# FFN causal convolution: state columns and tail columns moved from the vector engine to the scalar engine, ahead of the first tap

A Trainium2 kernel in raw Bass, reviewed for correctness before it was run.

## The reference

~~~python
import math
import jax, jax.numpy as jnp
from jax import lax
import numpy as np
D_MODEL = 1024
BATCH = 1
SEQ = 1024
DEPTH = 2
DEC_BATCH = 1
DEC_SEQ = 64
PAST_LEN = 512
CHUNK = 64
QBLK = 128
N_A = DEPTH // 2
N_B = DEPTH - N_A
H_A = 8
DK_A = 64
DV_A = 2 * DK_A
QA = H_A * 2 * DK_A
H_B = 16
KV_B = 4
G_B = H_B // KV_B
DH_B = 64
D_FF = 2816
CONV_W = 3
PLE_DIM = 256
N_BUCKETS = 32
MAX_DIST = 128
EPS = 1e-6
NEG = -1e30
kernel_name = "yoco_diffattn_fox_stream_step"
def rmsnorm(x, g):
    x32 = x.astype(jnp.float32)
    y = x32 * lax.rsqrt(jnp.mean(x32 * x32, axis=-1, keepdims=True) + EPS)
    return (y * g.astype(jnp.float32)).astype(x.dtype)
def t5_bucket(rel):
    half = N_BUCKETS // 2
    max_exact = half // 2
    ret = jnp.where(rel > 0, half, 0)
    n = jnp.abs(rel)
    nf = jnp.maximum(n, 1).astype(jnp.float32)
    large = max_exact + (jnp.log(nf / max_exact) / math.log(MAX_DIST / max_exact)
                         * (half - max_exact)).astype(jnp.int32)
    large = jnp.minimum(large, half - 1)
    return ret + jnp.where(n < max_exact, n, large)
def t5_bias(qpos, kpos, table):
    b = t5_bucket(kpos[None, :] - qpos[:, None])
    return jnp.take(table, b, axis=0).astype(jnp.float32).transpose(2, 0, 1)
def _diff_attend(q, k, v, lam, qpos, kpos, table):
    B, H, Q, _ = q.shape
    K = k.shape[2]
    q2 = q.reshape(B, H, Q, 2, DK_A)
    k2 = k.reshape(B, H, K, 2, DK_A)
    s = jnp.einsum('bhqmd,bhkmd->mbhqk', q2, k2).astype(jnp.float32) * (DK_A ** -0.5)
    s = s + t5_bias(qpos, kpos, table)[None, None]
    mask = (kpos[None, :] // CHUNK) <= (qpos[:, None] // CHUNK)
    s = jnp.where(mask, s, NEG)
    p = jax.nn.softmax(s, axis=-1)
    a = p[0] - lam * p[1]
    return jnp.einsum('bhqk,bhkd->bhqd', a.astype(v.dtype), v)
def diff_attn(h, w_qkv, lam_qk, subln, w_o, table, lam_init, past_k, past_v):
    B, T, _ = h.shape
    qkv = h @ w_qkv
    q, k, v = jnp.split(qkv, [QA, 2 * QA], axis=-1)
    q = q.reshape(B, T, H_A, 2 * DK_A).transpose(0, 2, 1, 3)
    k = k.reshape(B, T, H_A, 2 * DK_A).transpose(0, 2, 1, 3)
    v = v.reshape(B, T, H_A, DV_A).transpose(0, 2, 1, 3)
    l = lam_qk.astype(jnp.float32)
    lam = jnp.exp(jnp.sum(l[0] * l[1])) - jnp.exp(jnp.sum(l[2] * l[3])) + lam_init
    if past_k is None:
        nb = T // QBLK
        qb = q.reshape(B, H_A, nb, QBLK, 2 * DK_A).transpose(2, 0, 1, 3, 4)
        kpos = jnp.arange(T)
        def block(args):
            qi, bi = args
            return _diff_attend(qi, k, v, lam, bi * QBLK + jnp.arange(QBLK), kpos, table)
        o = lax.map(block, (qb, jnp.arange(nb)))
        o = o.transpose(1, 2, 0, 3, 4).reshape(B, H_A, T, DV_A)
    else:
        P = past_k.shape[2]
        k_all = jnp.concatenate([past_k.astype(k.dtype), k], axis=2)
        v_all = jnp.concatenate([past_v.astype(v.dtype), v], axis=2)
        o = _diff_attend(q, k_all, v_all, lam, P + jnp.arange(T), jnp.arange(P + T), table)
    o = rmsnorm(o, subln) * (1.0 - lam_init)
    y = o.transpose(0, 2, 1, 3).reshape(B, T, H_A * DV_A) @ w_o
    return y, k, v
def shared_kv(x, kv_norm, w_kvf, b_f):
    B, T, _ = x.shape
    z = rmsnorm(x, kv_norm) @ w_kvf
    k, v, f = jnp.split(z, [KV_B * DH_B, 2 * KV_B * DH_B], axis=-1)
    k = k.reshape(B, T, KV_B, DH_B).transpose(0, 2, 1, 3)
    v = v.reshape(B, T, KV_B, DH_B).transpose(0, 2, 1, 3)
    logf = jax.nn.log_sigmoid((f + b_f).astype(jnp.float32)).transpose(0, 2, 1)
    return k, v, logf
def _fox_attend(q, k, v, cq, ck, qpos, kpos):
    s = jnp.einsum('bngqd,bnkd->bngqk', q, k).astype(jnp.float32) * (DH_B ** -0.5)
    s = s + cq[..., :, None] - ck[..., None, :]
    s = jnp.where(kpos[None, :] <= qpos[:, None], s, NEG)
    p = jax.nn.softmax(s, axis=-1)
    return jnp.einsum('bngqk,bnkd->bngqd', p.astype(v.dtype), v)
def fox_attn(h, w_q, w_o, k, v, logf, blocked):
    B, T, _ = h.shape
    L = k.shape[2]
    q = (h @ w_q).reshape(B, T, KV_B, G_B, DH_B).transpose(0, 2, 3, 1, 4)
    c = jnp.cumsum(logf.astype(jnp.float32), axis=-1).reshape(B, KV_B, G_B, L)
    cq = c[..., L - T:]
    kpos = jnp.arange(L)
    if blocked:
        nb = T // QBLK
        qb = q.reshape(B, KV_B, G_B, nb, QBLK, DH_B).transpose(3, 0, 1, 2, 4, 5)
        cqb = cq.reshape(B, KV_B, G_B, nb, QBLK).transpose(3, 0, 1, 2, 4)
        def block(args):
            qi, ci, bi = args
            return _fox_attend(qi, k, v, ci, c, bi * QBLK + jnp.arange(QBLK), kpos)
        o = lax.map(block, (qb, cqb, jnp.arange(nb)))
        o = o.transpose(1, 2, 3, 0, 4, 5).reshape(B, KV_B, G_B, T, DH_B)
    else:
        o = _fox_attend(q, k, v, cq, c, (L - T) + jnp.arange(T), kpos)
    return o.transpose(0, 3, 1, 2, 4).reshape(B, T, H_B * DH_B) @ w_o
def conv_ffn(h, w_in, conv_w, conv_b, w_out, pad):
    T = h.shape[1]
    u = h @ w_in
    up = jnp.concatenate([pad.astype(u.dtype), u], axis=1)
    c = conv_b + sum(up[:, j:j + T] * conv_w[j] for j in range(CONV_W))
    g, val = jnp.split(c, 2, axis=-1)
    y = (jax.nn.silu(g) * val) @ w_out
    return y, up[:, up.shape[1] - (CONV_W - 1):]
def ple(x, p, g_norm, w_gate, w_proj):
    gate = jax.nn.sigmoid(rmsnorm(x, g_norm) @ w_gate)
    return (p @ w_proj) * gate
def _trunk(x, p, past, w):
    B = x.shape[0]
    new_ak, new_av, new_conv = [], [], []
    kb = vb = lfb = None
    k_all = v_all = lf_all = None
    for i in range(DEPTH):
        h = rmsnorm(x, w['attn_norm'][i])
        if i < N_A:
            pk = None if past is None else past['a_k'][i]
            pv = None if past is None else past['a_v'][i]
            lam_init = 0.8 - 0.6 * math.exp(-0.3 * i)
            y, k, v = diff_attn(h, w['w_qkv_a'][i], w['lambda_qk'][i], w['subln_a'][i],
                                w['w_o_a'][i], w['rel_bias'], lam_init, pk, pv)
            new_ak.append(k)
            new_av.append(v)
        else:
            if kb is None:
                h_kv_src = x_kv = x
                kb, vb, lfb = shared_kv(x_kv, w['kv_norm'], w['w_kvf_b'], w['b_f'])
                if past is None:
                    k_all, v_all, lf_all = kb, vb, lfb
                else:
                    k_all = jnp.concatenate([past['b_k'].astype(kb.dtype), kb], axis=2)
                    v_all = jnp.concatenate([past['b_v'].astype(vb.dtype), vb], axis=2)
                    lf_all = jnp.concatenate([past['b_logf'].astype(jnp.float32), lfb], axis=-1)
            j = i - N_A
            y = fox_attn(h, w['w_q_b'][j], w['w_o_b'][j], k_all, v_all, lf_all, past is None)
        x = x + y
        if past is None:
            pad = jnp.zeros((B, CONV_W - 1, 2 * D_FF), x.dtype)
        else:
            pad = past['conv'][i]
        y, cs = conv_ffn(rmsnorm(x, w['ffn_norm'][i]), w['w_ffn_in'][i], w['ffn_conv_w'][i],
                         w['ffn_conv_b'][i], w['w_ffn_out'][i], pad)
        x = x + y
        new_conv.append(cs)
        x = x + ple(x, p[i], w['ple_norm'][i], w['w_ple_gate'][i], w['w_ple_proj'][i])
    y = rmsnorm(x, w['final_norm'])
    return y, jnp.stack(new_ak), jnp.stack(new_av), kb, vb, lfb, jnp.stack(new_conv)
def setup_inputs(seed: int = 0) -> dict:
    key = jax.random.key(seed)
    ks = jax.random.split(key, 32)
    def nrm(k, shape, scale):
        return jax.random.normal(k, shape, jnp.float32) * scale
    D = D_MODEL
    return {
        'x_prompt': nrm(ks[0], (BATCH, SEQ, D), 1.0),
        'x_sample': nrm(ks[1], (DEC_BATCH, DEC_SEQ, D), 1.0),
        'p_prompt': nrm(ks[2], (DEPTH, BATCH, SEQ, PLE_DIM), 1.0),
        'p_sample': nrm(ks[3], (DEPTH, DEC_BATCH, DEC_SEQ, PLE_DIM), 1.0),
        'cache_a_k': nrm(ks[4], (N_A, DEC_BATCH, H_A, PAST_LEN, 2 * DK_A), 1.0),
        'cache_a_v': nrm(ks[5], (N_A, DEC_BATCH, H_A, PAST_LEN, DV_A), 1.0),
        'cache_b_k': nrm(ks[6], (DEC_BATCH, KV_B, PAST_LEN, DH_B), 1.0),
        'cache_b_v': nrm(ks[7], (DEC_BATCH, KV_B, PAST_LEN, DH_B), 1.0),
        'cache_b_logf': jax.nn.log_sigmoid(nrm(ks[8], (DEC_BATCH, H_B, PAST_LEN), 1.0) + 2.0),
        'state_ffn_conv': nrm(ks[9], (DEPTH, DEC_BATCH, CONV_W - 1, 2 * D_FF), 1.0),
        'attn_norm': 1.0 + nrm(ks[10], (DEPTH, D), 0.01),
        'w_qkv_a': nrm(ks[11], (N_A, D, 3 * QA), D ** -0.5),
        'lambda_qk': nrm(ks[12], (N_A, 4, DK_A), 0.1),
        'subln_a': 1.0 + nrm(ks[13], (N_A, DV_A), 0.01),
        'w_o_a': nrm(ks[14], (N_A, H_A * DV_A, D), (H_A * DV_A) ** -0.5),
        'rel_bias': nrm(ks[15], (N_BUCKETS, H_A), 0.5),
        'kv_norm': 1.0 + nrm(ks[16], (D,), 0.01),
        'w_kvf_b': nrm(ks[17], (D, 2 * KV_B * DH_B + H_B), D ** -0.5),
        'b_f': 2.0 + nrm(ks[18], (H_B,), 0.1),
        'w_q_b': nrm(ks[19], (N_B, D, H_B * DH_B), D ** -0.5),
        'w_o_b': nrm(ks[20], (N_B, H_B * DH_B, D), (H_B * DH_B) ** -0.5),
        'ffn_norm': 1.0 + nrm(ks[21], (DEPTH, D), 0.01),
        'w_ffn_in': nrm(ks[22], (DEPTH, D, 2 * D_FF), D ** -0.5),
        'ffn_conv_w': nrm(ks[23], (DEPTH, CONV_W, 2 * D_FF), CONV_W ** -0.5),
        'ffn_conv_b': nrm(ks[24], (DEPTH, 2 * D_FF), 0.01),
        'w_ffn_out': nrm(ks[25], (DEPTH, D_FF, D), D_FF ** -0.5),
        'ple_norm': 1.0 + nrm(ks[26], (DEPTH, D), 0.01),
        'w_ple_gate': nrm(ks[27], (DEPTH, D, D), D ** -0.5),
        'w_ple_proj': nrm(ks[28], (DEPTH, PLE_DIM, D), PLE_DIM ** -0.5),
        'final_norm': 1.0 + nrm(ks[29], (D,), 0.01),
    }
def reference(x_prompt, x_sample, p_prompt, p_sample, cache_a_k, cache_a_v, cache_b_k,
              cache_b_v, cache_b_logf, state_ffn_conv, attn_norm, w_qkv_a, lambda_qk, subln_a,
              w_o_a, rel_bias, kv_norm, w_kvf_b, b_f, w_q_b, w_o_b, ffn_norm, w_ffn_in,
              ffn_conv_w, ffn_conv_b, w_ffn_out, ple_norm, w_ple_gate, w_ple_proj, final_norm):
    w = dict(attn_norm=attn_norm, w_qkv_a=w_qkv_a, lambda_qk=lambda_qk, subln_a=subln_a,
             w_o_a=w_o_a, rel_bias=rel_bias, kv_norm=kv_norm, w_kvf_b=w_kvf_b, b_f=b_f,
             w_q_b=w_q_b, w_o_b=w_o_b, ffn_norm=ffn_norm, w_ffn_in=w_ffn_in,
             ffn_conv_w=ffn_conv_w, ffn_conv_b=ffn_conv_b, w_ffn_out=w_ffn_out,
             ple_norm=ple_norm, w_ple_gate=w_ple_gate, w_ple_proj=w_ple_proj,
             final_norm=final_norm)
    past = dict(a_k=cache_a_k, a_v=cache_a_v, b_k=cache_b_k, b_v=cache_b_v,
                b_logf=cache_b_logf, conv=state_ffn_conv)
    y_prompt, a_k_p, a_v_p, b_k_p, b_v_p, b_logf_p, conv_p = _trunk(x_prompt, p_prompt, None, w)
    y_sample, a_k_s, a_v_s, b_k_s, b_v_s, b_logf_s, conv_s = _trunk(x_sample, p_sample, past, w)
    return (y_prompt, y_sample, a_k_p, a_v_p, b_k_p, b_v_p, b_logf_p, conv_p,
            a_k_s, a_v_s, b_k_s, b_v_s, b_logf_s, conv_s)
_drawn_inputs = setup_inputs
def setup_inputs(seed=0):
    import zlib
    import numpy as np
    out = dict(_drawn_inputs(seed))
    spreads = {}
    factors = {'cache_b_logf': 28.199,
     'attn_norm': 4.536,
     'subln_a': 7.956,
     'kv_norm': 23.065,
     'ffn_norm': 5.054,
     'ffn_conv_b': 7.19,
     'ple_norm': 64.0,
     'final_norm': 34.438,
     'cache_a_k': 8.0,
     'cache_a_v': 8.0,
     'cache_b_k': 3.498,
     'cache_b_v': 5.118,
     'b_f': 3.295}
    for name, (base, spread) in spreads.items():
        noise = np.random.default_rng([zlib.crc32(name.encode()), seed]).standard_normal(out[name].shape)
        drawn = base * np.exp(spread * noise) if base else spread * noise
        out[name] = __import__('jax').numpy.asarray(drawn.astype(out[name].dtype))
    for name, factor in factors.items():
        out[name] = (out[name] * factor).astype(out[name].dtype)
    return out
~~~

## The kernel before

This version passed the check below.

Parts that the change does not touch are left out, as marked.

~~~python
from contextlib import ExitStack
import numpy as np
import concourse.bass as bass
from concourse import mybir
F32 = mybir.dt.float32
F32R = mybir.dt.float32r
ALU = mybir.AluOpType
ACT = mybir.ActivationFunctionType
AX = mybir.AxisListType
P = 128
D = 1024
KT = D // P
TP, TS = 1024, 64
T = TP + TS
PAST = 512
DFF = 2816
NFF = DFF // P
NU = 2 * NFF
HA, DVA = 8, 128
HB, KVB, DHB = 16, 4, 64
PLE = 256
EPS = 1e-6
NEG = -1e30
LAM_INIT = 0.8 - 0.6
SEGS = [(0, 384), (384, 384), (768, 320)]
BLOCKS = [(128 * b, 128) for b in range(8)] + [(T - 128, 128)]
NK = TP + PAST + TS
RELW = 384
CHUNK = 1024
A_CHUNKS, A_JOBS = 8, 16
PAIRS = NFF - 2
F_ADDS = 6
F_CHUNKS, F_JOBS = 4 + 4 * 5 + 2, 8 + 4 * 5 * 5 + 22
U_KEPT = 12 + 3 * PAIRS
JOB_BANKS = (7, 1, 2, 4, 6, 5, 0, 3)
LAST_BANKS = (7, 4, 6, 5, 3)
P_CHUNKS, P_JOBS = 2 + 8, 22 + 16
KVF = (5, 10)
B_CHUNKS, B_JOBS = 16, 32
# ... lines 40 to 66 left out
ADDS = {"A": 0, "F0": 24, "B": 24 + 24 * F_ADDS, "F1": 48 + 24 * F_ADDS}
GS = {"A": group_starts("A"), "B": group_starts("B")}
NG = {k: v[-1] for k, v in GS.items()}
TILES_A = 72
AT_STEP = (("K", 1), ("Q", 1), ("V", 1), ("K", 2), ("Q", 2), ("V", 2), ("Q", 0), ("K", 0), ("V", 0))
TOKENS = {0: ("V", 0), 1: ("K", 1), 3: ("V", 1), 4: ("K", 2), 5: ("C", 0), 6: ("V", 2), 8: ("K", 0)}
# ... lines 73 to 103 left out
TURNED_A = turn_order_a()
SLOT_A = {turn: i for i, turn in enumerate(TURNED_A)}
KV_TURNS, T_KVF = [0, 4, 8, 11], 14
UNITS, TILES_B = 8, 72
EARLY_CHUNKS, EARLY_K = 2, 6
EARLY_FILL = ((0, 0, 0, 3, 0), (0, 0, 0, 2, 1), (0, 2, 2, 2, 0), (0, 1, 3, 2, 0), (1, 1, 0, 1, 0),
# ... lines 110 to 135 left out
def program(nc, x_prompt, x_sample, p_prompt, p_sample, cache_a_k, cache_a_v, cache_b_k, cache_b_v,
# ... lines 137 to 142 left out
    with ctx:
# ... lines 144 to 283 left out
        ps = ctx.enter_context(nc.psum_tensor("ps", [P, 8, 512], F32))
        psf = ps[:, :, :].rearrange("p a b -> p (a b)")
        rel_dram = nc.dram_tensor("rel_rows_dram", [P, 8, RELW], F32, kind="Internal")
        oah_dram = nc.dram_tensor("out_a_high_dram", [P, KT, T], F32, kind="Internal").ap()
        oal_dram = nc.dram_tensor("out_a_low_dram", [P, KT, T], F32, kind="Internal").ap()
        kh_dram = nc.dram_tensor("keys_high_dram", [2 * P, NK], F32, kind="Internal").ap()
        kl_dram = nc.dram_tensor("keys_low_dram", [2 * P, NK], F32, kind="Internal").ap()
        ch_dram = nc.dram_tensor("gates_high_dram", [16, NK], F32, kind="Internal").ap()
        cl_dram = nc.dram_tensor("gates_low_dram", [16, NK], F32, kind="Internal").ap()
        ff_dram = nc.dram_tensor("ff_dram", [P, NFF, T], F32, kind="Internal").ap()
        t4h_dram = nc.dram_tensor("t4_high_dram", [P, 2, 384], F32, kind="Internal").ap()
        t4l_dram = nc.dram_tensor("t4_low_dram", [P, 2, 384], F32, kind="Internal").ap()
        oh_dram = nc.dram_tensor("out_high_dram", [P, KT, T], F32, kind="Internal").ap()
        ol_dram = nc.dram_tensor("out_low_dram", [P, KT, T], F32, kind="Internal").ap()
        def sem(name):
            return ctx.enter_context(nc.semaphore(name))
# ... lines 300 to 371 left out
        G_ATTN, G_FFN, G_PLE, G_KV, G_FIN = 0, 16, 32, 48, 56
        NORMS = [G_ATTN, G_FFN, G_PLE, None, G_FFN + 8, G_PLE + 8, G_FIN]
# ... lines 374 to 379 left out
        TB, FB, HB, VB = len(TURNED_A) + T_KVF, T_KVF, 8 * NG["A"], 8 * NG["A"]
# ... lines 381 to 388 left out
        def _(sp):
# ... lines 390 to 506 left out
            def ffn(l):
# ... lines 508 to 576 left out
                for j in range(1, 6):
                    if j < 5:
                        sp.wait_ge(ff_low, f0 + 4 * j)
                        if j == 4:
                            sp.wait_ge(ff_stored, FF_STORED + 16 * (f0 + NFF))
                        load_tiles(j + 1)
                    for h in range(4 if j < 5 else 2):
# ... lines 584 to 692 left out
        def _(pool):
# ... lines 694 to 719 left out
            def weigh(c, gain):
# ... lines 721 to 724 left out
                pool.tensor_tensor(rows, rows, gains[:, gain:gain + KT].unsqueeze(2).broadcast_to([P, KT, P]),
                                   ALU.mult).then_inc(w_gained, 1)
                pool.wait_ge(w_gained, c - at["K"][0] + 1)
            def splits(first, end, ffn=None):
# ... lines 729 to 743 left out
            def pair_weights(l, n):
                c0, m = at[f"F{l}"][0], PAIRS * l + n
                S = slots[l]
# ... lines 747 to 894 left out
            def scale(n):
                w, c = width_b(n), 2 * (n % 4)
                pool.wait_ge(rz_done, 72 + n + 1)
                for m, scaled in enumerate((scaled0, scaled1)):
                    probs = p_b[n % 3][m][:, 0:w]
                    pool.tensor_tensor(probs, probs, rz[:, c + m:c + m + 1].broadcast_to([P, w]), ALU.mult).then_inc(scaled, 1)
            split_values(0)
            for s in range(3):
# ... lines 903 to 940 left out
        def _(pe):
# ... lines 942 to 945 left out
            def column_jobs(c, i, per, before=None, first_h=None, segments=(0, 1, 2), first_k=0):
# ... lines 947 to 949 left out
                for s in segments:
# ... lines 951 to 959 left out
                    m.then_inc(gemm_done if s < 2 else chunk_done, 1)
            def row_jobs(c, i, per, hi, lo, freed, jobs_before, always=False, ready=None, banks=4):
                for half in range(2):
                    slot = (c + half) % 2
# ... lines 964 to 1239 left out
            def ffn(l):
# ... lines 1241 to 1244 left out
                S = slots[l]
                def first_up(c):
# ... lines 1247 to 1257 left out
                    for q in (2, 3):
                        column_jobs(c + q, 0, 0, lambda s, q=q: pe.wait_ge(u_kept, u0 + ((1, 2, 5)[s] if q == 2 else 7 + s)))
                def product(bank, name, hi, lo, start):
                    for k in range(4):
# ... lines 1262 to 1264 left out
                def pair(n):
                    m, kept = PAIRS * l + n, u0 + 12 + 3 * (n - 1)
                    pe.wait_ge(blk_split, BLK_SPLIT + 7 * m + 1)
                    pe.wait_ge(u_kept, kept + 2 if n else u0 + 10)
                    product(0, "A11", h_first[:, :, 0:384], l_first[:, :, 0:384], True).then_inc(part_done, 1)
                    if n:
                        pe.wait_ge(u_kept, kept + 3)
                    product(5, "A11", h_first[:, :, 768:T], l_first[:, :, 768:T], True).then_inc(blk_done, 1)
                    pe.wait_ge(blk_split, BLK_SPLIT + 7 * m + 2)
                    if n:
                        pe.wait_ge(sums_made, SUMS_MADE + 6 * (m - 1) + 3)
                    else:
                        pe.wait_ge(u_kept, u0 + 12)
                        pe.wait_ge(comb_low, COMB_LOW + 16 * l + 14)
                    product(2, "S3", t_hi[2], t_lo[2], True).then_inc(blk_done, 1)
# ... lines 1280 to 1290 left out
                    if n:
                        pe.wait_ge(sums_made, SUMS_MADE + 6 * (m - 1) + 6)
                    product(3, "S1", t_hi[0], t_lo[0], True).then_inc(blk_done, 1)
                    pe.wait_ge(sums_made, SUMS_MADE + 6 * m + 1)
                    pe.wait_ge(p1_kept, P1_KEPT + m + 1)
                    product(0, "A12", h_second[:, :, 0:384], l_second[:, :, 0:384], False).then_inc(part_done, 1)
                    product(5, "A12", h_second[:, :, 768:T], l_second[:, :, 768:T], False).then_inc(blk_done, 1)
                    pe.wait_ge(blk_split, BLK_SPLIT + 7 * m + 7)
                    pe.wait_ge(sums_made, SUMS_MADE + 6 * m + 5)
                    product(3, "S4", h_second[:, :, 384:768], l_second[:, :, 384:768], False).then_inc(blk_done, 1)
                def down(j):
                    b, tiles, wide = j % 2, 4 if j < 5 else 2, 2 if j < 5 else 4
                    for job in range(24):
# ... lines 1304 to 1309 left out
                        J = 24 * j + job
# ... lines 1311 to 1313 left out
                        else:
# ... lines 1315 to 1317 left out
                            elif J == 1:
                                pe.wait_ge(sums_made, SUMS_MADE + 6 * PAIRS * (l + 1) - 1)
                            elif J == 4:
                                pe.wait_ge(u_kept, u0 + U_KEPT - 2)
                            elif J == 5:
                                pe.wait_ge(u_kept, u0 + U_KEPT)
                            elif J == 7:
                                pe.wait_ge(sums_made, SUMS_MADE + 6 * PAIRS * (l + 1))
                        for k in range(tiles):
                            cc = 128 * wide * k + 128 * n
                            if job == 0:
                                pe.wait_ge(ff_low, NFF * l + 4 * j + k + 1)
                            m = three(ps[:, bank, 0:w], w_hi[c % 2][:, cc:cc + 128], w_lo[c % 2][:, cc:cc + 128],
                                      h_hi[:, 4 * b + k, a:a + w], h_lo[:, 4 * b + k, a:a + w], k == 0, k == tiles - 1)
# ... lines 1332 to 1335 left out
                for j in range(6):
                    down(j)
                pe.wait_ge(tail_set, 2 * NU * (l + 1))
                pe.wait_ge(u_kept, U_KEPT * (l + 1))
                for kind in range(2):
                    pe.transpose(ps[0:88, kind, 0:P], tail[:, 88 * kind:88 * kind + 88], ident[:, :]).then_inc(tail_turned, 1)
            def ple(l):
                c0 = at[f"P{l}"][0]
# ... lines 1344 to 1384 left out
            FILL = ((0, 0, 0, 3, 0), (0, 0, 0, 2, 1), (0, 1, 1, 0, 0), (0, 0, 3, 0, 0), (1, 1, 0, 1, 0),
# ... lines 1386 to 1456 left out
        def _(act):
# ... lines 1458 to 1662 left out
            def ffn(l):
                c0, g0 = at[f"F{l}"]
                u0, f0 = NU * l, NFF * l
                S = slots[l]
                def combined_high(k):
                    made = 12 * l + 3 * k
                    for i, t in enumerate((0, 2, 1)):
                        act.wait_ge(comb_made, COMB_MADE + made + i + 1)
                        act.activation(t_hi[t][:, k, :], t_raw[t][:, k, :], ACT.Copy).then_inc(comb_high, 1)
                def fourth_high(k):
                    act.wait_ge(comb_hn, COMB_HN + 4 * l + k + 1)
                    if k >= 2:
                        act.wait_ge(gemm_done, g0 + 8)
                    act.activation(t4_hi[k], t4_sum[l][k], ACT.Copy).then_inc(fourth_made, 1)
                def first_tap(unit, t, kind):
                    n = t + NFF * kind
                    act.wait_ge(pad_done, unit + 1)
                    if t:
                        act.wait_ge(ff_made, f0 + t)
                    elif kind:
                        stored, before = comb_stored[0]
                        act.wait_ge(stored, before + 32 * (l + 1))
                    act.activation((cg, cv)[kind], ubuf[kind][:, 2:T + 4], ACT.Identity, scale=conv_c[l][:, n + 88:n + 89],
                                   bias=conv_c[l][:, n + 132:n + 133]).then_inc(conv_step, 1)
                def block_high(name):
                    act.activation(S[name][0], S[name][2], ACT.Copy).then_inc(blk_high, 1)
                def loaded_high(name, n):
                    act.wait_ge(blk_loaded[name], BLK_LOADED + 16 * (PAIRS * l + n + 1))
                    block_high(name)
                def made_high(name, n, made):
                    act.wait_ge(s_made, S_MADE + 4 * (PAIRS * l + n) + made)
                    block_high(name)
                def last_segment(ub, bank):
                    act.activation(ub[:, 2 + 768:2 + 1024], ps[:, bank, 0:256], ACT.Copy)
                    act.activation(ub[:, 1028:1028 + TS], ps[:, bank, 256:320], ACT.Copy).then_inc(u_kept, 1)
                def sigmoid(t, unit):
                    act.wait_ge(conv_step, 3 * unit + 3)
                    if t:
                        act.wait_ge(ff_stored, FF_STORED + 16 * (f0 + t))
# ... lines 1702 to 1705 left out
                def tile_high(j, k):
                    b = j % 2
                    act.wait_ge(ff_loaded[b][k], FF_LOADED + 16 * ((3 if k < 2 or b == 0 else 2) * l + j // 2 + 1))
                    if j == 0:
                        act.wait_ge(blk_done, BLK_DONE + 8 * (PAIRS * (l + 1) - 1) + 4)
                    elif j == 1:
                        act.wait_ge(blk_done, BLK_DONE + 8 * PAIRS * (l + 1))
                    else:
                        act.wait_ge(chunk_done, c0 + 4 + 4 * (j - 1))
                    act.activation(h_hi[:, 4 * b + k, :], ff_raw[b][:, k, :] if j else ff_first[:, k, :], ACT.Copy).then_inc(ff_high, 1)
                def kept(q, s):
                    ub, (a, w) = ubuf[q % 2], SEGS[s]
                    bank = 3 + s if q == 1 else s
                    if s == 0 and q >= 2:
# ... lines 1720 to 1726 left out
                    if s < 2:
                        act.activation(ub[:, 2 + a:2 + a + w], ps[:, bank, 0:w], ACT.Copy).then_inc(u_kept, 1)
                    else:
                        last_segment(ub, bank)
                def first_copied(n):
                    m = PAIRS * l + n
                    act.wait_ge(part_done, PART_DONE + 2 * m + 1)
                    if m:
                        act.wait_ge(sums_made, SUMS_MADE + 6 * (m - 1) + 2)
                    act.activation(p1_sum, ps[:, 0, 0:384], ACT.Copy).then_inc(p1_kept, 1)
                def pair(n):
                    m, unit = PAIRS * l + n, u0 + 4 + 2 * n
                    more = n < PAIRS - 1
                    if n:
                        first_tap(unit - 1, n + 1, 0)
                        first_copied(n)
                        loaded_high("A12", n)
                        made_high("S4", n, 4)
                        sigmoid(n + 1, unit - 1)
                    if more:
                        loaded_high("A11", n + 1)
                        loaded_high("A21", n + 1)
                        made_high("S3", n + 1, 1)
                    else:
                        act.wait_ge(blk_done, BLK_DONE + 8 * m + 3)
                        weights_high(c0 + 4, 0)
                    act.wait_ge(blk_done, BLK_DONE + 8 * m + 4)
                    act.wait_ge(conv_step, 3 * (unit - 1) if n else 3 * unit)
                    last_segment(ubuf[1], 6)
                    if more:
                        loaded_high("A22", n + 1)
                        made_high("S2", n + 1, 2)
                        first_tap(unit, n + 2, 1)
                        made_high("S1", n + 1, 3)
                    else:
                        for k in range(4):
                            tile_high(0, k)
                        first_tap(unit, n + 2, 1)
                    act.wait_ge(part_done, PART_DONE + 2 * m + 2)
                    act.wait_ge(conv_step, 3 * unit)
                    act.activation(ubuf[0][:, 2:386], ps[:, 0, 0:384], ACT.Copy).then_inc(u_kept, 1)
                    act.wait_ge(blk_done, BLK_DONE + 8 * m + 7)
                    last_segment(ubuf[0], 5)
                kept(0, 0)
                kept(0, 1)
                kept(1, 0)
                kept(1, 1)
                weights_high(c0 + 2, 0)
                combined_high(0)
                kept(0, 2)
                fourth_high(0)
                combined_high(1)
                weights_high(c0 + 3, 0)
                first_tap(u0, 0, 0)
                fourth_high(1)
                kept(1, 2)
                combined_high(2)
                act.preload_act_table_set("sigmoid_and_others")
                kept(2, 0)
                kept(2, 1)
                kept(2, 2)
                first_tap(u0 + 1, 0, 1)
                combined_high(3)
                loaded_high("A11", 0)
                loaded_high("A21", 0)
                made_high("S3", 0, 1)
                kept(3, 0)
                fourth_high(2)
                fourth_high(3)
                kept(3, 1)
                sigmoid(0, u0 + 1)
                loaded_high("A22", 0)
                kept(3, 2)
                act.wait_ge(comb_low, COMB_LOW + 16 * (l + 1))
                made_high("S2", 0, 2)
                made_high("S1", 0, 3)
                first_tap(u0 + 2, 1, 0)
                first_copied(0)
                loaded_high("A12", 0)
                first_tap(u0 + 3, 1, 1)
                made_high("S4", 0, 4)
                sigmoid(1, u0 + 3)
                for n in range(PAIRS):
                    pair(n)
                act.wait_ge(blk_done, BLK_DONE + 8 * (PAIRS * (l + 1) - 1) + 8)
                weights_high(c0 + 5, 0)
                first_tap(u0 + NU - 1, NFF - 1, 0)
                sigmoid(NFF - 1, u0 + NU - 1)
                for c in range(c0 + 6, c0 + F_CHUNKS):
                    j, h = divmod(c - c0 - 6, 4)
                    if j < 4 or j == 4 and h < 2:
                        tile_high(j + 1, h)
                    weights_high(c, 0)
            def ple(l, n):
                c0, g0 = at[f"P{l}"]
                act.wait_ge(chunk_done, c0 - 2)
                act.wait_ge(ff_low, NFF * (l + 1))
                act.dma_start(ptok[:, 0:8, :], p_prompt[l, 0].rearrange("(b p) d -> p b d", p=P)).then_inc(p_loaded, 16)
                act.dma_start(ptok[0:TS, 8, :], p_sample[l, 0]).then_inc(p_loaded, 16)
# ... lines 1826 to 1897 left out
            def keys_high(p):
                act.wait_ge(kvf_kept, 3 * p + 6)
                act.wait_ge(kk_stored, 32 * p)
                act.activation(kk_hi[:, 0:TP], kvraw[p][:, 0:TP], ACT.Copy).then_inc(kk_high, 1)
                act.activation(kk_hi[:, TP + PAST:NK], kvraw[p][:, TP:T], ACT.Copy).then_inc(kk_high, 1)
            def cached_high(p):
                k = KV_TURNS[p] + 3
                act.wait_ge(t_done, len(TURNED_A) + k + 1)
                act.activation(kk_hi[:, TP:TP + PAST], ps[:, 4 + k % 2, 0:PAST], ACT.Copy).then_inc(kk_high, 1)
            ck, gk = at["K"]
            def keep_kv(n, segments):
# ... lines 1909 to 1926 left out
            act.wait_ge(lf_step_v, 10)
            act.dma_start(b_lf_p[0], fb[5][:, 0:TP]).then_inc(lf_stored, 16)
            act.dma_start(b_lf_s[0], fb[5][:, TP:T]).then_inc(lf_stored, 16)
            keep_kv(2, (1, 2))
            act.wait_ge(lf_step_v, 13)
            act.activation(c_first[:, 0:TP], fb[0][:, 0:TP], ACT.Copy, scale=-1.0).then_inc(c_high, 1)
            act.activation(c_first[:, TP:NK], fb[3][:, 0:PAST + TS], ACT.Copy, scale=-1.0).then_inc(c_high, 1)
            keep_kv(3, (0,))
            store_kv(2)
# ... lines 1936 to 1986 left out
        def _(dve):
# ... lines 1988 to 2015 left out
            def normalise(n, last=False, steps=range(24)):
# ... lines 2017 to 2022 left out
                for j in steps:
# ... lines 2024 to 2037 left out
                    if col is None:
                        dve.tensor_tensor(dst, x[:, k, a:a + w], rstd[:, a:a + w], ALU.mult).then_inc(hn_done, 1)
                    else:
                        dve.scalar_tensor_tensor(dst, x[:, k, a:a + w], gains[:, col + k:col + k + 1], rstd[:, a:a + w],
                                                 ALU.mult, ALU.mult).then_inc(hn_done, 1)
                    if j >= 1 and not last:
                        low(j - 1)
# ... lines 2045 to 2060 left out
            dve.tensor_tensor(lam_prod.rearrange("p (a d) -> p a d", a=2), lam4[:, :, 0, :], lam4[:, :, 1, :],
                              ALU.mult).then_inc(setup_v, 1)
            dve.wait_ge(setup_v, 1)
            dve.tensor_reduce(lsum, lam_prod.rearrange("p (a d) -> p a d", a=2), AX.X, ALU.add).then_inc(setup_v, 1)
            def first_normalised(steps):
# ... lines 2066 to 2070 left out
                for j in steps:
# ... lines 2072 to 2076 left out
                    dve.scalar_tensor_tensor(first_hn(j)[:, 0:w], x[:, k, a:a + w], gains[:, G_ATTN + k:G_ATTN + k + 1],
                                             rstd[:, a:a + w], ALU.mult, ALU.mult).then_inc(hn_done, 1)
                    if j > steps[0]:
                        low(j - 1)
                low(steps[-1])
            first_normalised(range(16))
            dve.tensor_scalar(gsub, sub_in, (1.0 - LAM_INIT) * float(np.sqrt(DVA)), None, ALU.mult).then_inc(setup_v, 1)
            dve.wait_ge(setup_a, 3)
            dve.tensor_tensor(nlam, lexp[:, 1:2], lexp[:, 0:1], ALU.subtract).then_inc(setup_v, 1)
# ... lines 2086 to 2104 left out
            def difference(n):
# ... lines 2106 to 2112 left out
                dve.scalar_tensor_tensor(ratio[:, b:b + 1], zsum[:, z:z + 1], rz[:, c + 1:c + 2], nlam, ALU.mult,
                                         ALU.mult).then_inc(ratio_done, 1)
                dve.wait_ge(ratio_done, n + 1)
                dve.scalar_tensor_tensor(probs[:, 0, 0:w], probs[:, 1, 0:w], ratio[:, b:b + 1], probs[:, 0, 0:w],
                                         ALU.mult, ALU.add).then_inc(diff_done, 1)
            def output_kept(n):
                dve.wait_ge(pv_done, first_turn_a(n + 1))
# ... lines 2120 to 2122 left out
            def output_scaled(n):
                c, b = 2 * (n % 4), n % 2
                dve.wait_ge(orstd_done, n + 1)
                dve.tensor_scalar(otok[b], otok[b], orstd[:, b:b + 1], rz[:, c:c + 1], ALU.mult, ALU.mult).then_inc(on_done, 1)
            def output_turned(n):
                h, t = divmod(n, 9)
# ... lines 2129 to 2132 left out
                a, b = (128 * t, 128 * t + 128) if t < 8 else (TP, T)
                dve.tensor_scalar(o_raw[:, a:b], ps[:, 4 + i % 2, P - (b - a):P], gsub, None, ALU.mult).then_inc(ot_kept, 1)
            def tokens_kept(kind, index):
                i = SLOT_A[kind, index]
# ... lines 2137 to 2147 left out
            def queries_low_a(h, s):
# ... lines 2149 to 2151 left out
                dve.scalar_tensor_tensor(q_lo[:, a:a + w], ps[:, j if j < 3 else 7, 0:w], 0.125, q_hi[:, a:a + w].bitcast(F32),
                                         ALU.mult, ALU.subtract).then_inc(qkv_kept, 1)
            def queries_low(U, s, bank):
                a, w = SEGS[s]
# ... lines 2156 to 2171 left out
            EARLY_ENDS = early_ends()
# ... lines 2173 to 2223 left out
            def ffn(l):
                c0, g0 = at[f"F{l}"]
                u0, f0 = NU * l, NFF * l
                for s in range(2):
                    dve.memset(ubuf[s][:, 0:2], 0.0).then_inc(pad_set, 1)
                dve.wait_ge(pad_set, 2 * (l + 1))
                n0 = 1 + 3 * l
# ... lines 2231 to 2237 left out
                    for i, t in enumerate((0, 2, 1)):
                        dve.wait_ge(comb_high, COMB_HIGH + done + i + 1)
                        dve.tensor_tensor(t_lo[t][:, k, :], t_raw[t][:, k, :], t_hi[t][:, k, :].bitcast(F32),
                                          ALU.subtract).then_inc(comb_low, 1)
                def fourth_low(k):
                    dve.wait_ge(fourth_made, FOURTH_MADE + 4 * l + k + 1)
                    dve.tensor_tensor(t4_lo[k], t4_sum[l][k], t4_hi[k].bitcast(F32), ALU.subtract).then_inc(comb_low, 1)
                def tile_low(j, k):
                    b = j % 2
                    dve.wait_ge(ff_high, f0 + 4 * j + k + 1)
                    dve.tensor_tensor(h_lo[:, 4 * b + k, :], ff_raw[b][:, k, :] if j else ff_first[:, k, :], h_hi[:, 4 * b + k, :].bitcast(F32),
                                      ALU.subtract).then_inc(ff_low, 1)
                def padded(unit, t, kind, ready, sums=0):
                    ub = ubuf[kind]
                    n = t + NFF * kind
                    cw = conv_c[l]
                    dve.wait_ge(u_kept, U_KEPT * l + ready)
                    if sums:
                        dve.wait_ge(sums_made, SUMS_MADE + sums)
                    dve.tensor_scalar(ub[:, 1026:1028], two_columns(cw, n + 176), 1.0, None, ALU.mult).then_inc(pad_done, 1)
                    for part, a in ((0, TP), (1, T + 2)):
                        dve.tensor_scalar(two_columns(tail, n + 88 * part), ub[:, a:a + 2], 1.0, None,
                                          ALU.mult).then_inc(tail_set, 1)
                def tapped(unit, t, kind):
                    ub, dst = ubuf[kind], (cg, cv)[kind]
                    n = t + NFF * kind
                    cw = conv_c[l]
                    def col(a):
                        return cw[:, n + a:n + a + 1]
                    dve.wait_ge(conv_step, 3 * unit + 1)
                    dve.scalar_tensor_tensor(dst, ub[:, 1:T + 3], col(44), dst, ALU.mult, ALU.add).then_inc(conv_step, 1)
                    dve.wait_ge(conv_step, 3 * unit + 2)
                    dve.scalar_tensor_tensor(dst, ub[:, 0:T + 2], col(0), dst, ALU.mult, ALU.add).then_inc(conv_step, 1)
                def filtered(unit, t, kind, ready, sums=0):
                    padded(unit, t, kind, ready, sums)
                    tapped(unit, t, kind)
                def gate_tile(t, unit):
                    dve.wait_ge(sig_done, f0 + t + 1)
                    dve.tensor_tensor(cg, cg, sig, ALU.mult).then_inc(gated, 1)
                    dve.wait_ge(gated, f0 + t + 1)
                    dve.wait_ge(conv_step, 3 * unit + 3)
                    dve.tensor_tensor(ffr[:, 0:TP], cg[:, 0:TP], cv[:, 0:TP], ALU.mult)
                    dve.tensor_tensor(ffr[:, TP:T], cg[:, TP + 2:T + 2], cv[:, TP + 2:T + 2],
                                      ALU.mult).then_inc(ff_made, 1)
                def gate_half(n):
                    unit = u0 + 5 + 2 * n
                    padded(unit, 2 + n, 0, 12 + 3 * n + 3, 6 * (PAIRS * l + n) + 6)
                    if n == PAIRS - 1:
                        add_tiles(0, range(2))
                    tapped(unit, 2 + n, 0)
                    if n < PAIRS - 1:
                        last_low(n + 1)
                    else:
                        add_tiles(0, range(2, 4))
                    gate_tile(2 + n, unit)
                def last_low(n):
                    m = PAIRS * l + n
                    hi, lo, raw = slots[l]["A12"]
                    dve.wait_ge(s_made, S_MADE + 4 * m + 4)
                    dve.wait_ge(blk_high, BLK_HIGH + 8 * m + 7)
                    dve.tensor_tensor(lo, raw, hi.bitcast(F32), ALU.subtract).then_inc(sums_made, 1)
                def pair(n):
                    m, unit = PAIRS * l + n, u0 + 4 + 2 * n
                    if n:
                        gate_half(n - 1)
                    dve.wait_ge(blk_done, BLK_DONE + 8 * m + 5)
                    dve.wait_ge(p1_kept, P1_KEPT + m + 1)
                    dve.tensor_tensor(u2_sum, p1_sum, ps[:, 1, 0:384], ALU.add).then_inc(sums_made, 1)
                    dve.wait_ge(sums_made, SUMS_MADE + 6 * m + 2)
                    dve.tensor_tensor(u3_sum, u2_sum, ps[:, 2, 0:384], ALU.add).then_inc(sums_made, 1)
                    dve.wait_ge(sums_made, SUMS_MADE + 6 * m + 3)
                    dve.tensor_tensor(ubuf[1][:, 2:386], u3_sum, ps[:, 4, 0:384], ALU.add).then_inc(sums_made, 1)
                    dve.wait_ge(blk_done, BLK_DONE + 8 * m + 6)
                    dve.tensor_tensor(ubuf[1][:, 386:770], u3_sum, ps[:, 3, 0:384], ALU.add).then_inc(sums_made, 1)
                    if n == PAIRS - 1:
                        for k in range(4):
                            tile_low(0, k)
                    filtered(unit, 2 + n, 1, 12 + 3 * n + 1, 6 * m + 5)
                    dve.wait_ge(blk_done, BLK_DONE + 8 * m + 8)
                    dve.tensor_tensor(ubuf[0][:, 386:770], u2_sum, ps[:, 3, 0:384], ALU.add).then_inc(sums_made, 1)
                def add_tiles(j, jobs=range(24)):
                    for job in jobs:
                        h, r = divmod(job, 6)
                        c, g = c0 + 4 + 4 * j + h, g0 + 8 + 20 * j + 5 * h
                        if r < 5:
                            dve.wait_ge(gemm_done, g + r + 1)
                        else:
                            dve.wait_ge(chunk_done, c + 1)
                        a, w = SEGS[job % 3]
                        xs = x[:, job // 3, a:a + w]
                        dve.tensor_tensor(xs, xs, ps[:, JOB_BANKS[(24 * j + job) % 8], 0:w], ALU.add).then_inc(add_done, 1)
                        if job % 6 == 3 and (j < 4 or job < 12):
                            tile_low(j + 1, h)
                dve.wait_ge(hl_done, 24 * n0 + 24)
                combined_fourth(0)
                combined_low(0)
                combined_fourth(1)
                padded(u0, 0, 0, 5)
                fourth_low(0)
                combined_low(1)
                fourth_low(1)
                tapped(u0, 0, 0)
                padded(u0 + 1, 0, 1, 6)
                combined_fourth(2)
                combined_low(2)
                tapped(u0 + 1, 0, 1)
                combined_fourth(3)
                combined_low(3)
                fourth_low(2)
                fourth_low(3)
                gate_tile(0, u0 + 1)
                padded(u0 + 2, 1, 0, 9)
                tapped(u0 + 2, 1, 0)
                padded(u0 + 3, 1, 1, 12)
                last_low(0)
                tapped(u0 + 3, 1, 1)
                gate_tile(1, u0 + 3)
                for n in range(PAIRS):
                    pair(n)
                gate_half(PAIRS - 1)
                add_tiles(0, range(4, 24))
                for j in range(1, 5):
                    add_tiles(j)
                add_rows(c0 + 24, g0 + 108, 0, 0, 0, squares_between(2 + 3 * l, 22), LAST_BANKS)
                for kind in range(2):
                    dve.wait_ge(tail_turned, 2 * l + kind + 1)
                    dve.tensor_copy(tail_rows[:, kind, :], ps[0:88, kind, 0:P]).then_inc(tail_kept, 1)
            def ple(l, n):
# ... lines 2366 to 2373 left out
                st = n
                def sums(i, first=False, last=False):
                    for q in range(2):
                        for s, (a, w) in enumerate(SEGS):
# ... lines 2378 to 2384 left out
                            dve.wait_ge(gate_done, j)
                            dve.tensor_tensor(pn, pn, gate[:, s, 0:w], ALU.mult).then_inc(gated_pj, 1)
                            dve.wait_ge(gated_pj, j)
                            dve.tensor_tensor(xn, xn, pn, ALU.add).then_inc(ple_added, 1)
                        if not first and not (last and q):
                            dve.wait_ge(sq_done, reg(i, 2, 7 * st + q))
                            dve.wait_ge(acc_done, reg(i, 2, 6 * st + q - 2))
                            dve.tensor_tensor(acc, acc, sq[(q + 1) % 2], ALU.add).then_inc(acc_done, 1)
                sums(0, True)
                with dve.Fori(1, 3) as i:
                    sums(i)
# ... lines 2396 to 2422 left out
            dve.wait_ge(kvf_kept, 3)
            dve.scalar_tensor_tensor(fb[1], fb[0], -1.0, fb[0], ALU.mult, ALU.max).then_inc(lf_step_v, 1)
            dve.wait_ge(lf_step_a, 1)
            dve.tensor_scalar(fb[3], fb[2], 1.0, None, ALU.add).then_inc(lf_step_v, 1)
# ... lines 2427 to 2435 left out
            step(5)
            dve.tensor_tensor(fb[5], fb[2], fb[5], ALU.mult).then_inc(lf_step_v, 1)
            dve.wait_ge(lf_step_a, 2)
            step(6)
            dve.tensor_tensor(fb[5], fb[4], fb[5], ALU.mult).then_inc(lf_step_v, 1)
            dve.scalar_tensor_tensor(fb[1], fb[1], 0.0, fb[2], ALU.is_equal, ALU.mult).then_inc(lf_step_v, 1)
            keys_low(1)
            keep_turned(1)
# ... lines 2444 to 2447 left out
            step(10)
            dve.tensor_copy(lcat[:, PAST:PAST + TS], fb[5][:, TP:T]).then_inc(lf_step_v, 1)
            dve.wait_ge(lf_loaded, 16)
            step(11)
# ... lines 2452 to 2462 left out
            dve.scalar_tensor_tensor(c_second[:, TP:NK], fb[3][:, 0:PAST + TS], -1.0, c_first[:, TP:NK].bitcast(F32),
                                     ALU.mult, ALU.subtract).then_inc(c_low, 1)
            keep_turned(3)
            for s in range(3):
# ... lines 2467 to 2497 left out
            for s in range(3):
                normalise(6, True, range(8 * s if s else 2, 8 * s + 8))
                for b in range(3 * s, 3 * s + 3):
# ... lines 2501 to 2503 left out
                    dve.tensor_copy(ytok[b % 4][:, 0:512], ps[:, 4 + 2 * b % 4, :]).then_inc(y_kept_v, 1)
def two_columns(buf, n):
    return buf[:, bass.ds(n, 2, step=44)]
def head_rows(dram, head, blocks):
# ... lines 2508 to 2513 left out
_INS = ["x_prompt", "x_sample", "p_prompt", "p_sample", "cache_a_k", "cache_a_v", "cache_b_k", "cache_b_v",
# ... lines 2515 to 2517 left out
_OUTS = [(1, TP, D), (1, TS, D), (1, 1, HA, TP, P), (1, 1, HA, TP, P), (1, KVB, TP, DHB), (1, KVB, TP, DHB),
# ... lines 2519 to 2529 left out
def kernel(**inputs):
# ... lines 2531 to 2536 left out
    for name, a in given.items():
        arrays[f"in_{name}"] = a
        args.append(nc.dram_tensor(f"in_{name}", a.shape, mybir.dt.from_np(a.dtype), kind="ExternalInput").ap())
    for n, shape in enumerate(_OUTS):
        args.append(nc.dram_tensor(f"out_{n}", shape, F32, kind="ExternalOutput").ap())
# ... lines 2542 to 2545 left out
~~~

## The change

The change takes the small `padded` copies off the vector engine. The scalar engine now writes the two convolution-state columns into `ubuf` and saves the two pairs of tail columns, directly before the first tap that it already computes. The waits on `u_kept` and `sums_made` move with the copies, so the vector engine keeps the two later taps, the gating and the sums. This shortens the vector queue and removes a hand-off between the engines for every half tile.

~~~diff
--- before.py
+++ after.py
@@ -1673,10 +1673,17 @@
                     act.wait_ge(comb_hn, COMB_HN + 4 * l + k + 1)
                     if k >= 2:
                         act.wait_ge(gemm_done, g0 + 8)
                     act.activation(t4_hi[k], t4_sum[l][k], ACT.Copy).then_inc(fourth_made, 1)
-                def first_tap(unit, t, kind):
+                def first_tap(unit, t, kind, ready, sums=0):
+                    ub = ubuf[kind]
                     n = t + NFF * kind
+                    act.wait_ge(u_kept, U_KEPT * l + ready)
+                    if sums:
+                        act.wait_ge(sums_made, SUMS_MADE + sums)
+                    act.activation(ub[:, 1026:1028], two_columns(conv_c[l], n + 176), ACT.Copy).then_inc(pad_done, 1)
+                    for part, a in ((0, TP), (1, T + 2)):
+                        act.activation(two_columns(tail, n + 88 * part), ub[:, a:a + 2], ACT.Copy).then_inc(tail_set, 1)
                     act.wait_ge(pad_done, unit + 1)
                     if t:
                         act.wait_ge(ff_made, f0 + t)
                     elif kind:
@@ -1737,9 +1744,9 @@
                 def pair(n):
                     m, unit = PAIRS * l + n, u0 + 4 + 2 * n
                     more = n < PAIRS - 1
                     if n:
-                        first_tap(unit - 1, n + 1, 0)
+                        first_tap(unit - 1, n + 1, 0, 12 + 3 * n, 6 * (m - 1) + 6)
                         first_copied(n)
                         loaded_high("A12", n)
                         made_high("S4", n, 4)
                         sigmoid(n + 1, unit - 1)
@@ -1755,14 +1762,14 @@
                     last_segment(ubuf[1], 6)
                     if more:
                         loaded_high("A22", n + 1)
                         made_high("S2", n + 1, 2)
-                        first_tap(unit, n + 2, 1)
+                        first_tap(unit, n + 2, 1, 12 + 3 * n + 1, 6 * m + 5)
                         made_high("S1", n + 1, 3)
                     else:
                         for k in range(4):
                             tile_high(0, k)
-                        first_tap(unit, n + 2, 1)
+                        first_tap(unit, n + 2, 1, 12 + 3 * n + 1, 6 * m + 5)
                     act.wait_ge(part_done, PART_DONE + 2 * m + 2)
                     act.wait_ge(conv_step, 3 * unit)
                     act.activation(ubuf[0][:, 2:386], ps[:, 0, 0:384], ACT.Copy).then_inc(u_kept, 1)
                     act.wait_ge(blk_done, BLK_DONE + 8 * m + 7)
@@ -1776,17 +1783,17 @@
                 kept(0, 2)
                 fourth_high(0)
                 combined_high(1)
                 weights_high(c0 + 3, 0)
-                first_tap(u0, 0, 0)
+                first_tap(u0, 0, 0, 5)
                 fourth_high(1)
                 kept(1, 2)
                 combined_high(2)
                 act.preload_act_table_set("sigmoid_and_others")
                 kept(2, 0)
                 kept(2, 1)
                 kept(2, 2)
-                first_tap(u0 + 1, 0, 1)
+                first_tap(u0 + 1, 0, 1, 6)
                 combined_high(3)
                 loaded_high("A11", 0)
                 loaded_high("A21", 0)
                 made_high("S3", 0, 1)
@@ -1799,19 +1806,19 @@
                 kept(3, 2)
                 act.wait_ge(comb_low, COMB_LOW + 16 * (l + 1))
                 made_high("S2", 0, 2)
                 made_high("S1", 0, 3)
-                first_tap(u0 + 2, 1, 0)
+                first_tap(u0 + 2, 1, 0, 9)
                 first_copied(0)
                 loaded_high("A12", 0)
-                first_tap(u0 + 3, 1, 1)
+                first_tap(u0 + 3, 1, 1, 12)
                 made_high("S4", 0, 4)
                 sigmoid(1, u0 + 3)
                 for n in range(PAIRS):
                     pair(n)
                 act.wait_ge(blk_done, BLK_DONE + 8 * (PAIRS * (l + 1) - 1) + 8)
                 weights_high(c0 + 5, 0)
-                first_tap(u0 + NU - 1, NFF - 1, 0)
+                first_tap(u0 + NU - 1, NFF - 1, 0, U_KEPT, 6 * PAIRS * (l + 1))
                 sigmoid(NFF - 1, u0 + NU - 1)
                 for c in range(c0 + 6, c0 + F_CHUNKS):
                     j, h = divmod(c - c0 - 6, 4)
                     if j < 4 or j == 4 and h < 2:
@@ -2246,19 +2253,8 @@
                     b = j % 2
                     dve.wait_ge(ff_high, f0 + 4 * j + k + 1)
                     dve.tensor_tensor(h_lo[:, 4 * b + k, :], ff_raw[b][:, k, :] if j else ff_first[:, k, :], h_hi[:, 4 * b + k, :].bitcast(F32),
                                       ALU.subtract).then_inc(ff_low, 1)
-                def padded(unit, t, kind, ready, sums=0):
-                    ub = ubuf[kind]
-                    n = t + NFF * kind
-                    cw = conv_c[l]
-                    dve.wait_ge(u_kept, U_KEPT * l + ready)
-                    if sums:
-                        dve.wait_ge(sums_made, SUMS_MADE + sums)
-                    dve.tensor_scalar(ub[:, 1026:1028], two_columns(cw, n + 176), 1.0, None, ALU.mult).then_inc(pad_done, 1)
-                    for part, a in ((0, TP), (1, T + 2)):
-                        dve.tensor_scalar(two_columns(tail, n + 88 * part), ub[:, a:a + 2], 1.0, None,
-                                          ALU.mult).then_inc(tail_set, 1)
                 def tapped(unit, t, kind):
                     ub, dst = ubuf[kind], (cg, cv)[kind]
                     n = t + NFF * kind
                     cw = conv_c[l]
@@ -2267,11 +2263,8 @@
                     dve.wait_ge(conv_step, 3 * unit + 1)
                     dve.scalar_tensor_tensor(dst, ub[:, 1:T + 3], col(44), dst, ALU.mult, ALU.add).then_inc(conv_step, 1)
                     dve.wait_ge(conv_step, 3 * unit + 2)
                     dve.scalar_tensor_tensor(dst, ub[:, 0:T + 2], col(0), dst, ALU.mult, ALU.add).then_inc(conv_step, 1)
-                def filtered(unit, t, kind, ready, sums=0):
-                    padded(unit, t, kind, ready, sums)
-                    tapped(unit, t, kind)
                 def gate_tile(t, unit):
                     dve.wait_ge(sig_done, f0 + t + 1)
                     dve.tensor_tensor(cg, cg, sig, ALU.mult).then_inc(gated, 1)
                     dve.wait_ge(gated, f0 + t + 1)
@@ -2280,9 +2273,8 @@
                     dve.tensor_tensor(ffr[:, TP:T], cg[:, TP + 2:T + 2], cv[:, TP + 2:T + 2],
                                       ALU.mult).then_inc(ff_made, 1)
                 def gate_half(n):
                     unit = u0 + 5 + 2 * n
-                    padded(unit, 2 + n, 0, 12 + 3 * n + 3, 6 * (PAIRS * l + n) + 6)
                     if n == PAIRS - 1:
                         add_tiles(0, range(2))
                     tapped(unit, 2 + n, 0)
                     if n < PAIRS - 1:
@@ -2311,9 +2303,9 @@
                     dve.tensor_tensor(ubuf[1][:, 386:770], u3_sum, ps[:, 3, 0:384], ALU.add).then_inc(sums_made, 1)
                     if n == PAIRS - 1:
                         for k in range(4):
                             tile_low(0, k)
-                    filtered(unit, 2 + n, 1, 12 + 3 * n + 1, 6 * m + 5)
+                    tapped(unit, 2 + n, 1)
                     dve.wait_ge(blk_done, BLK_DONE + 8 * m + 8)
                     dve.tensor_tensor(ubuf[0][:, 386:770], u2_sum, ps[:, 3, 0:384], ALU.add).then_inc(sums_made, 1)
                 def add_tiles(j, jobs=range(24)):
                     for job in jobs:
@@ -2331,25 +2323,21 @@
                 dve.wait_ge(hl_done, 24 * n0 + 24)
                 combined_fourth(0)
                 combined_low(0)
                 combined_fourth(1)
-                padded(u0, 0, 0, 5)
                 fourth_low(0)
                 combined_low(1)
                 fourth_low(1)
                 tapped(u0, 0, 0)
-                padded(u0 + 1, 0, 1, 6)
                 combined_fourth(2)
                 combined_low(2)
                 tapped(u0 + 1, 0, 1)
                 combined_fourth(3)
                 combined_low(3)
                 fourth_low(2)
                 fourth_low(3)
                 gate_tile(0, u0 + 1)
-                padded(u0 + 2, 1, 0, 9)
                 tapped(u0 + 2, 1, 0)
-                padded(u0 + 3, 1, 1, 12)
                 last_low(0)
                 tapped(u0 + 3, 1, 1)
                 gate_tile(1, u0 + 3)
                 for n in range(PAIRS):
~~~

## The check

The check is the build for the chip, then a run in the instruction-level simulator with its race detector on. The run must end, and the outputs must be finite and agree with the reference within bounds. The ways it can end:

A. it passes
B. a data race: two accesses to the same memory (SBUF, PSUM or DRAM) that nothing orders, a PSUM bank conflict among them
C. a semaphore race: a wait that different increments can meet, or an increment or clear that is not ordered with a wait and can change what the wait sees
D. deadlock or hang: instructions wait on each other for ever, whether the build finds the cycle, the simulator stops, or the run times out
E. NaN or inf turns up in an output or on the way
F. wrong values: finite, but they differ from the reference by more than the check allows
G. a read of memory that was never written or still holds another tile's data, or an access out of bounds
H. the build refuses the kernel: no space, an operand or instruction that the hardware rules do not allow, or a check of the builder such as low-precision accumulation
I. the chip stops the program with an error

## The review, before the run

**Counts.** ACT visits units u0, u0+1, u0+2, u0+3. After that, pair n does u0+3+2n (for n > 0) and then u0+4+2n, and u0+NU-1 comes last. So `act.wait_ge(pad_done, unit + 1)` is met by ACT's own increment each time. `tail_set` gets 2 per unit, 88 per layer, which matches PE's `2 * NU * (l + 1)`. The `ready` values are reached by earlier ACT code: 5 after `kept(0, 2)`, 6 after `kept(1, 2)`, 9 after `kept(2, 2)`, 12 after `kept(3, 2)`, then 12+3n+1 and 12+3n. The `sums` values equal the old DVE ones. No wait depends on later ACT work, so no deadlock appears.

**`ubuf`.** The state write at 1026:1028 must follow DVE's taps of the previous unit of that kind. In the pairs, `act.wait_ge(conv_step, 3 * (unit - 1) if n else 3 * unit)` and `act.wait_ge(conv_step, 3 * unit)` precede the segment writes, so the state write is covered too. Columns 386:770 come from DVE, and ACT now waits for them on `sums_made`. DVE's reads are ordered through ACT's first tap. This is safe.

**`tail`.** PE reads it after `tail_set`. Layer 1 writes come after ACT has waited on PE's layer 1 matmuls, which follow the transposes. This is safe.

**`conv_c`.** ACT already reads other columns of it as scale and bias. How columns 176 and up are filled is not shown, which leaves a small risk.

**Numerics.** A Copy activation of fp32 replaces a multiply by 1.0. The strided two-column operand is an ordinary free-dimension step. Nothing to object to.

**`conv_step`.** This needs the most care, because two engines increment it. Per unit ACT adds one and DVE adds two. DVE waits for 3·unit+1, does the second tap, waits for 3·unit+2 (its own increment), and does the third tap on the same `dst`. This holds only if ACT cannot add for unit+1 before DVE's second tap of unit has counted. Formerly `padded(unit + 1)` stood after `tapped(unit)` in DVE's queue, so DVE's `pad_done` gave that order. Now `pad_done` is ACT's own and says nothing about DVE. A replacement is needed at each unit:

- u0+1: `kept(2, 0)` reuses `ubuf[0]`, so it must wait for unit u0 to finish. That line is hidden, but the reuse requires it.
- u0+2: `sigmoid(0, u0 + 1)` waits for `3 * unit + 3`. Safe.
- u0+4: `conv_step` at `3 * unit` when n is 0. Safe.
- Later kind 0 units: `sums_made` 6(m-1)+6 is incremented after `tapped(unit, 2 + n, 1)` on DVE. Safe.
- Later kind 1 units: `sums_made` 6m+5 follows `gate_half(n - 1)`. Safe.
- u0+3: `first_tap(u0 + 3, 1, 1, 12)` passes no `sums`. After `first_tap(u0 + 2, 1, 0, 9)` ACT waits in layer 0 for `part_done`, the A12 load, its own `u_kept`, its own `pad_done`, and `ff_made` f0+1. That last count comes from `gate_tile(0, u0 + 1)`, which DVE issues before `tapped(u0 + 2, 1, 0)`. No visible wait covers DVE's taps of u0+2.

In layer 0, unit 2: ACT brings `conv_step` to 7. DVE's second tap should bring 8, but ACT's first tap of unit 3 can bring 8 as well. DVE's `dve.wait_ge(conv_step, 3 * unit + 2)` can then pass while the second tap is still writing `cg`, and the third tap reads `cg`. ACT normally has a copy, a block conversion, three small copies and a long activation in between, so the run may time out in the right order and give right values. A detector that asks for order, not luck, should still object. The same place recurs in layer 1.

The least trusted place is `first_tap(u0 + 3, 1, 1, 12)` against `tapped(u0 + 2, 1, 0)`. A second doubt is `combined_fourth(2)`, which no longer follows DVE's wait for `u_kept` 6, and the placement of `t4_sum` is hidden.

Chances: A 17%, B 12%, C 64%, D 2%, E 0.5%, F 1.5%, G 1%, H 1.5%, I 0.5%.

Forecast: C

## The result

The version failed with a semaphore race.

~~~text
SemaphoreRace: DVE (I-32748) waits for semaphore $191 conv_step >= 8, which can be met by DVE (I-32746) (incremented it to 8) and also by Activation (I-26416) (incremented it to 9): on hardware the wait may pass after either.
~~~

## The repair

A later version passed the same check. Against the failing version:

~~~diff
--- before.py
+++ after.py
@@ -1678,18 +1678,20 @@
                     ub = ubuf[kind]
                     n = t + NFF * kind
                     act.wait_ge(u_kept, U_KEPT * l + ready)
                     if sums:
                         act.wait_ge(sums_made, SUMS_MADE + sums)
                     act.activation(ub[:, 1026:1028], two_columns(conv_c[l], n + 176), ACT.Copy).then_inc(pad_done, 1)
                     for part, a in ((0, TP), (1, T + 2)):
                         act.activation(two_columns(tail, n + 88 * part), ub[:, a:a + 2], ACT.Copy).then_inc(tail_set, 1)
                     act.wait_ge(pad_done, unit + 1)
+                    if unit:
+                        act.wait_ge(conv_step, 3 * unit)
                     if t:
                         act.wait_ge(ff_made, f0 + t)
                     elif kind:
                         stored, before = comb_stored[0]
                         act.wait_ge(stored, before + 32 * (l + 1))
                     act.activation((cg, cv)[kind], ubuf[kind][:, 2:T + 4], ACT.Identity, scale=conv_c[l][:, n + 88:n + 89],
                                    bias=conv_c[l][:, n + 132:n + 133]).then_inc(conv_step, 1)
                 def block_high(name):
                     act.activation(S[name][0], S[name][2], ACT.Copy).then_inc(blk_high, 1)
~~~

## Why

**The fault.** Two engines count on `conv_step`. For each unit the scalar engine (ACT) adds one in `first_tap`, and the vector engine (DVE) adds two in `tapped`. DVE waits by absolute value: `dve.wait_ge(conv_step, 3 * unit + 1)` before the second tap and `dve.wait_ge(conv_step, 3 * unit + 2)` before the third. The second of these is meant to see DVE's own second tap. That reading holds only if ACT cannot add for unit+1 before DVE's second tap has counted.

**What gave the order before.** In the passing version `padded(u0 + 3, 1, 1, 12)` stood after `tapped(u0 + 2, 1, 0)` in DVE's queue. ACT's first tap of unit 3 waited for that `pad_done`. By then DVE's wait before the third tap of unit 2 had already passed. The change moves the `pad_done` increment to ACT. `act.wait_ge(pad_done, unit + 1)` is now met by ACT's own copy and says nothing about DVE.

**The arithmetic.** In layer 0, `u0` is 0. A wait for 8 fits only `3 * unit + 2` with unit 2, so it is the wait before the third tap of unit 2.

- Units 0 and 1 bring the count to 6.
- ACT's first tap of unit 2 brings it to 7.
- DVE's second tap brings it to 8, which is the message's I-32746.
- ACT's first tap of unit 3 brings it to 9 in the simulated order, which is I-26416. At that value ACT has added four times and DVE five.

Between its first taps of units 2 and 3, ACT waits for these:

- `part_done` in `first_copied(0)`;
- the A12 load;
- its own `u_kept`;
- its own `pad_done`;
- `ff_made` at `f0 + t`, with t = 1.

That last count comes from `gate_tile(0, u0 + 1)`, which DVE issues before `tapped(u0 + 2, 1, 0)`. None of these orders ACT's increment after DVE's second tap. Without such an order, 7 plus ACT's increment is also 8, and the wait cannot tell which increment it saw.

**The repair.** The added lines `if unit:` and `act.wait_ge(conv_step, 3 * unit)` stand before the first tap's activation. The value 3·unit takes all increments of the units before it. DVE cannot begin the current unit's taps early, because they need 3·unit+1. So ACT adds for unit+1 only after the third tap of unit has landed, and each value has one possible source. This is a real order between the engines, so it cures the fault and does not merely silence the check.

It adds no cycle of waits at the failing place. The taps in `tapped(u0 + 2, 1, 0)` wait on ACT only for the first tap of unit 2, which precedes the new wait in ACT's queue. For unit 0 nothing precedes, hence the `if`. In each layer `u0 + 2` and the units from `u0 + 4` on already have an order through `sums_made`, `sigmoid` or earlier `conv_step` waits in the printed code, so there the new wait appears redundant. The diff contains nothing else.

**Not settled.** The run names one wait. It does not show whether the same place in layer 1 would have been reported too, though the code has the same shape there. Whether unit 1 depended on the repair turns on `kept`, part of which is left out.

## On a chip

It could do harm: if ACT's first tap of unit 3 finished before DVE's second tap of unit 2, the third tap could start early and read stale columns of `cg`, giving wrong values without an error. This rests on the code and on the Trainium skill's VectorE page, which reports stale reads between consecutive DVE instructions with no semaphore between them. In the simulated run DVE's second tap counted before ACT's first tap of unit 3; no wrong value was shown, and a chip was not run.

## The review in hindsight

The review forecast C and named the wait, the unit and the two increments that the tool reported. The deciding step was to ask what `pad_done` had been ordering besides the copied columns: "Now `pad_done` is ACT's own and says nothing about DVE." It then looked for a replacement at each unit and found none at `first_tap(u0 + 3, 1, 1, 12)`, because `ff_made` f0+1 comes from `gate_tile(0, u0 + 1)`, ahead of `tapped(u0 + 2, 1, 0)`.

Its remark that the run may time out in the right order agrees with the message as far as the wait for 8 goes: DVE reaches 8 and ACT then reaches 9. ACT's increment still came ahead of the one from DVE's third tap, which was meant to be the ninth. The step for u0+1 was inferred from buffer reuse behind a left-out line and marked as such. No real flaw shows in the reasoning that led to the letter.

## What to carry to other kernels

When work moves from one engine to another, list every order that its semaphore gave, not only the data it announced. A wait that becomes met by the engine's own increment no longer orders that engine after the other one. Where two engines increment one semaphore and wait on absolute values, check at each step that the other engine cannot add its next increment early. Here a wait by that other engine for the full count of the previous round restored the order.
